# Transformer layer with state-space branch, causal and paged latent attention, and feed-forward

A Trainium2 kernel in Tile, and a series of changes to it. Each change is traced through the code, then its result is given.

The kernel runs one layer over 1024 prompt tokens and 64 new tokens, with fp32 operands split into high and low F32R parts so that TensorE matmuls keep their precision. In the paged part a loop over 128 pages loads rows through `page_load`, splits them, and forms scores in PSUM with `score`; every 16 pages complete one of 8 sequences. For each sequence a generator `chain(b)` computes the softmax and the weighted sum over 17 blocks, and it is resumed by `tick()` in between the page work, so several chains are in progress at once. PSUM tiles come from pools with few slots, such as the single `mA` and `mB` banks of `psM`, while many SBUF tiles come from an arena that starts with 38 slots. The code is issued under `tc.manual_schedule()`, and Tile derives the semaphores and the slot waits from the accesses.

## The inputs

The reference program's inputs, by name, type and shape:

~~~text
x_prompt: float32 [1, 1024, 1024]
x_sample: float32 [8, 8, 1024]
p_prompt: float32 [1, 1, 1024, 256]
p_sample: float32 [1, 8, 8, 256]
cache_ckv: float32 [1, 160, 128, 256]
cache_kpe: float32 [1, 160, 128, 32]
state_ssm_re: float32 [1, 8, 32, 64]
state_ssm_im: float32 [1, 8, 32, 64]
page_table: int32 [8, 16]
norm_attn_g: float32 [1, 1024]
w_in: float32 [1, 1024, 3232]
q_norm_g: float32 [1, 384]
w_uq: float32 [1, 384, 8, 96]
kv_norm_g: float32 [1, 256]
w_uk: float32 [1, 256, 8, 64]
w_uv: float32 [1, 256, 8, 64]
q_norm_nope_g: float32 [1, 64]
q_norm_rope_g: float32 [1, 16]
k_norm_nope_g: float32 [1, 64]
k_norm_rope_g: float32 [1, 16]
ssm_lam_re: float32 [1, 32, 64]
ssm_lam_im: float32 [1, 32, 64]
ssm_log_dt: float32 [1, 32]
ssm_b_re: float32 [1, 32, 64, 16]
ssm_b_im: float32 [1, 32, 64, 16]
ssm_c_re: float32 [1, 32, 16, 64]
ssm_c_im: float32 [1, 32, 16, 64]
ssm_d: float32 [1, 512]
w_glu: float32 [1, 512, 512]
w_branch_a: float32 [1, 512, 1024]
w_branch_b: float32 [1, 512, 1024]
w_out: float32 [1, 1024, 1024]
norm_ffn_g: float32 [1, 1024]
w_gate: float32 [1, 1024, 2816]
w_up: float32 [1, 1024, 2816]
w_down: float32 [1, 2816, 1024]
norm_ple_g: float32 [1, 1024]
w_ple_gate: float32 [1, 1024, 1024]
w_ple: float32 [1, 256, 1024]
~~~

## The kernel

This version passes the check below. Parts that the changes do not touch are left out, as marked.

~~~python
import math
from collections import deque
from contextlib import ExitStack
import numpy as np
import concourse.bass as bass
import concourse.tile as tile
from concourse import mybir
from concourse._compat import with_exitstack
F32 = mybir.dt.float32
F32R = mybir.dt.float32r
I32 = mybir.dt.int32
AF = mybir.ActivationFunctionType
ALU = mybir.AluOpType
AX = mybir.AxisListType
PSUM = bass.MemoryType.PSUM
DRAM = bass.MemoryType.DRAM
SEQ = 1024
NB = 8
NQ = 8
NS = NB * NQ
NT = SEQ + NS
CH = ((0, 368), (368, 728), (728, 1088))
TOK = [128 * i for i in range(8)] + [NT - 128]
NTT = 9
NCHK = NT // 8
NPC = SEQ // 8
NH = 8
NPAGE = 16
NBLK = NPAGE + 1
REC = 672
FT = 22
FBLK = (4, 4, 4, 4, 3, 3)
EPS = 1e-6
SCALE = 96 ** -0.5
NEG = -1e30
MAGIC = 12582912.0
TWO_PI = 6.283185005187988
N_SLOTS = 38
WRB = 2
SW0 = 11
WT = (5, 1, 6, 4, 9, 3, 1, 17, 11)
PVLAG = 3
WQ0 = 7
WS = 1
KY = (1, 2, 1, 2)
VQ = 1
SY = (2, 1, 2, 5, 3, 2)
SQE = 1
DPW = (6, 8, 4)
ZPRE = 10
CY = (1.5,)
CW = (1, 1, 2, 4, 3, 2, 1, 2, 2, 2, 3)
QKLAG = 2
WC = (4.5, 0.5, 0, 1)
ULAG = 2
AY = (5, 1, 1)
PPS = 2
QKORD = (7, 6, 5, 4, 2, 3, 1, 0)
PTN = 4
NYP = (1, 2, 2)
ORD = 'stp'
PPG = 4
LY = (1,)
LV = 2
PSL = 2
PLD = 9
NLAG = 3
NRING = 4
NLD = 2
HT2 = NT // 2
HT4 = NT // 4
U_FF = 53
U_DN = U_FF + 2 * (FT - 1)
PROD = ((1, "a", 1), (2, "b", 1), (6, "a", 0), (7, "a", 0), (5, "c", 1), (3, "c", 0), (4, "a", 0))
class Arena:
    def __init__(self, pool, n):
        self.q = deque()
        self.total = 0
        self.tags = {}
        self.live = {}
        self.n = 0
        self.grow(pool, n)
    def get(self, shape, dt=F32, name="t"):
# ... lines 84 to 88 left out
        t = tag[0].tile(list(shape), dt, name=nm, tag=tag[1])
# ... lines 90 to 92 left out
    def free(self, *ts):
        for t in ts:
            if isinstance(t, (list, tuple)):
                self.free(*t)
                continue
            tag, _ = self.tags.pop(id(t))
            del self.live[id(t)]
            self.q.append(tag)
    def grow(self, pool, n):
        for i in range(n):
            self.q.append((pool, f"s{self.total + i}"))
        self.total += n
def f(ap):
    return ap.bitcast(F32)
@with_exitstack
def body(ctx, tc, I, O):
    nc = tc.nc
    V, A, G, PE, SP = nc.vector, nc.scalar, nc.gpsimd, nc.tensor, nc.sync
    ctx.enter_context(tc.manual_schedule())
    cp = ctx.enter_context(tc.tile_pool(name="const", bufs=1))
    wp = ctx.enter_context(tc.tile_pool(name="wp", bufs=2))
    dr = ctx.enter_context(tc.tile_pool(name="dram", bufs=1, space=DRAM))
    cnt = [0]
    def T(pool, shape, dt=F32, name="c", tag=None, **k):
        cnt[0] += 1
        nm = f"{name}{cnt[0]}"
        return pool.tile(list(shape), dt, name=nm, tag=tag or nm, **k)
    cst = T(cp, list(I["cst"].shape), name="cst")
    col = 0
    def cslice(n):
        nonlocal col
        s = cst[:, col:col + n]
        col += n
        return s
# ... lines 127 to 147 left out
    NU = wsrc.shape[0]
    raws, his, los = {}, {}, {}
    nxt = {"load": 0, "split": 0, "blk": 0, "end": U_FF}
    def w_load():
        u = nxt["load"]
        if u < nxt["end"] and u < nxt["split"] + WRB:
            raws[u] = T(wp, [128, 8, 128], F32, "wr", tag="wr", bufs=WRB)
            SP.dma_start(raws[u], wsrc[u])
            nxt["load"] = u + 1
# ... lines 157 to 169 left out
    def w_block():
        b = nxt["blk"]
        nxt["blk"] = b + 1
        u, i = divmod(b, 8)
        if i == 0:
            while nxt["split"] <= min(u + 1, nxt["end"] - 1):
                w_split()
        return his[u][:, i, :], los[u][:, i, :]
    def w_unit():
        nxt["blk"] = -(-nxt["blk"] // 8) * 8
        w = w_block()
        u = nxt["blk"] // 8
        nxt["blk"] += 7
        return his[u].rearrange("p b c -> p (b c)"), los[u].rearrange("p b c -> p (b c)")
    side = []
    def spawn(gen, wait=0):
        side.append([gen, wait])
    def tick(n=1):
        for s in list(side):
            s[1] -= n
            if s[1] <= 0:
                try:
                    s[1] = next(s[0]) or 1
                except StopIteration:
                    side.remove(s)
    def drain():
        while side:
            tick(1000)
    sb = ctx.enter_context(tc.tile_pool(name="sb", bufs=1))
    S = Arena(sb, N_SLOTS)
    def split(hi, lo, x, g=None, leng=None):
        if g is None:
            A.activation(hi, x, AF.Copy)
            (leng or V).tensor_tensor(lo, x, f(hi), op=ALU.subtract)
        else:
            A.activation(hi, x, AF.Copy, scale=g)
            V.scalar_tensor_tensor(lo, x, g, f(hi), op0=ALU.mult, op1=ALU.subtract)
    def mm3(ps, xh, xl, first, last, w=None, chunks=CH, tk=True):
        wh, wl = w or w_block()
        for j, (a, b) in enumerate(((wh, xh), (wh, xl), (wl, xh))):
            for c, (c0, c1) in enumerate(chunks):
                PE.matmul(ps[c][:, :c1 - c0], a, b[:, c0:c1], start=first and j == 0, stop=last and j == 2)
        if tk:
            tick()
    def rsqrt(out, x, n, t1, t2):
        V.tensor_scalar(t1, x, 1.0 / n, EPS, op0=ALU.mult, op1=ALU.add)
        V.tensor_scalar(out.bitcast(I32), t1.bitcast(I32), -0.5, 1597463007.0, op0=ALU.mult, op1=ALU.add)
        for _ in range(3):
            V.tensor_tensor(t2, out, out, op=ALU.mult)
            V.scalar_tensor_tensor(t2, t2, -0.5, t1, op0=ALU.mult, op1=ALU.mult)
            V.scalar_tensor_tensor(out, t2, 1.5, out, op0=ALU.add, op1=ALU.mult)
    def small(shape, dt=F32):
        return T(cp, shape, dt, "sm", tag="sm%d" % int(np.prod(shape[1:])), bufs=2 if np.prod(shape[1:]) > 200 else 4)
    def token_sums(x, y=1):
        yield y
        p = m1()
        for t in range(NTT):
            PE.matmul(p[:, t * 2:t * 2 + 2], x[:, TOK[t]:TOK[t] + 128], ones[:, 0:2], start=True, stop=True)
        S.free(x)
        return p[:, :NTT * 2].rearrange("p (t n) -> p t n", n=2)
    def run(gen):
        try:
            while True:
                next(gen)
        except StopIteration as e:
            return e.value
# ... lines 236 to 244 left out
    def stats(acc, n, out, rb, y=(1, 1, 2)):
# ... lines 246 to 249 left out
        p = yield from token_sums(acc[0], y[1])
        rsqrt(out, p[:, :, 0], n, small([128, NTT]), small([128, NTT]))
        yield y[2]
        row_bcast(m1, out, rb)
    def sum_squares(k, x, acc):
        if k < 2:
            A.activation(acc[k], x, AF.Square)
        else:
            s = S.get([128, NT], name="sq")
            A.activation(s, x, AF.Square)
            V.tensor_tensor(acc[k % 2], acc[k % 2], s, op=ALU.add)
            S.free(s)
# ... lines 262 to 268 left out
    pM = ctx.enter_context(tc.tile_pool(name="psM", bufs=1, space=PSUM))
    psA = tc.tile_pool(name="psA", bufs=1, space=PSUM)
    pA = psA.__enter__()
    mi = [0]
    def d3():
        return [T(pA, [128, 512], F32, "d", tag="d", bufs=6) for _ in range(3)]
    def m1(tag=None):
        mi[0] += 1
        return T(pM, [128, 512], F32, "m", tag=tag or ("mA", "mB")[mi[0] % 2])
    onesr = T(cp, [128, 8], F32R, name="onesr")
    ind8r = T(cp, [128, 32], F32R, name="ind8r")
# ... lines 280 to 299 left out
    def u_raw(m):
        t = S.get([128, NT], name="ur")
        for c, (c0, c1) in enumerate(CH):
            A.activation(t[:, c0:c1], ps2[m][c][:, :c1 - c0], AF.Copy)
        uraw.append(t)
# ... lines 305 to 332 left out
    def mtile(evac):
        ps = d3()
        for k in range(8):
            mm3(ps, xh[k], xl[k], k == 0, k == 7)
        evac(ps)
    def ev_gate(m, dst):
        def ev(ps):
            t = S.get([128, NT], name="gt")
            for c, (c0, c1) in enumerate(CH):
                V.tensor_tensor(t[:, c0:c1], ps[c][:, :c1 - c0], Rb[:, c0:c1], op=ALU.mult)
            A.activation(t, t, AF.Sigmoid)
            G.dma_start(dst[m], t)
            S.free(t)
        return ev
    def u_store(m, src):
        t = S.get([128, 8, NCHK], name="u")
        for c, (c0, c1) in enumerate(CH):
            V.tensor_tensor(t[:, :, c0 // 8:c1 // 8].rearrange("p s j -> p j s"),
                            src[c].rearrange("p (j s) -> p j s", s=8),
                            Rb[:, c0:c1].rearrange("p (j s) -> p j s", s=8), op=ALU.mult)
        G.dma_start(uS[m].rearrange("p (s j) -> p s j", s=8), t)
        S.free(t)
    def ev_u(m):
        def ev(ps):
            if m == 2:
                for i in range(2):
                    u_store(i, [uraw[i][:, c0:c1] for c0, c1 in CH])
                    S.free(uraw[i])
            u_store(m, [ps[c][:, :c1 - c0] for c, (c0, c1) in enumerate(CH)])
        return ev
    Cab = S.get([128, 2, 32, 16], name="Cab")
    SP.dma_start(Cab, I["Cab"])
    SM = {}
    def ssm_tables():
# ... lines 367 to 369 left out
        def tiny(dt=F32):
            tn[0] += 1
            if dt is F32:
                return tp[(tn[0] - 1) // 32][:, (tn[0] - 1) % 32, :]
            return T(cp, [128, 32], dt, "tr")
        def tt(a, b, op, out=None):
            o = tiny() if out is None else out
            V.tensor_tensor(o, a, b, op=op)
            return o
        def frac(p):
            k = tiny()
            V.tensor_scalar(k, p, MAGIC, MAGIC, op0=ALU.add, op1=ALU.subtract)
            return tt(p, k, ALU.subtract)
        def fine_exp(out, x, sh):
            b = [S.get(sh, name="fe") for _ in range(4)]
            ki = S.get(sh, I32, name="fi")
            y, k, r, p = b
            V.tensor_scalar(y, x, -87.0, 88.0, op0=ALU.max, op1=ALU.min)
            V.tensor_scalar(k, y, 1.4426950408889634, MAGIC, op0=ALU.mult, op1=ALU.add)
            V.tensor_scalar(k, k, MAGIC, None, op0=ALU.subtract)
# ... lines 390 to 412 left out
        def ts(a, c):
            o = tiny()
            V.tensor_scalar(o, a, c, None, op0=ALU.mult)
            return o
# ... lines 417 to 431 left out
        def wrap():
            V.tensor_scalar(kk, ph, MAGIC, MAGIC, op0=ALU.add, op1=ALU.subtract)
            V.tensor_tensor(ph, ph, kk, op=ALU.subtract)
# ... lines 435 to 479 left out
        BB = S.get([128, 2, 32, 16], name="BB")
# ... lines 481 to 490 left out
    def ssm_block(q):
# ... lines 492 to 498 left out
        X = [S.get([128, 4, 9, 16], name="X") for _ in range(2)]
# ... lines 500 to 508 left out
        Y = S.get([128, 8, 8, 16], name="Y")
# ... lines 510 to 518 left out
        for hf in range(2):
            kp = S.get([16, 4, 240], name="kp")
            G.memset(kp[:, :, 0:112], 0.0)
            p = m1()
            for i in range(4):
                g = 4 * hf + i
# ... lines 525 to 530 left out
            if WS & 1:
                yield 1
            p = m1()
            for i in range(4):
                PE.transpose(p[:, i * 128:(i + 1) * 128], Y[:, 4 * hf + i].rearrange("p s c -> p (s c)"), ident)
# ... lines 536 to 558 left out
        for g in range(0, 8, 3):
            n = min(3, 8 - g)
            p = m1()
            for i in range(n):
                PE.matmul(p[:, i * NCHK:(i + 1) * NCHK], Mi[:, g + i, :], ug[:, g + i, :], start=True, stop=True)
# ... lines 564 to 567 left out
        yield WT[3]
        f3 = lambda x: x.rearrange("p g a b -> p g (a b)")
        vp = v[:, :, 0:NPC]
        def rot(src):
            V.tensor_tensor(f3(t1), src, f3(Tc), op=ALU.mult)
            V.tensor_tensor(f3(t2)[0:64], src[64:128], f3(Ts)[64:128], op=ALU.mult)
            V.tensor_tensor(f3(t2)[64:128], src[0:64], f3(Ts)[0:64], op=ALU.mult)
# ... lines 575 to 597 left out
        for g in range(0, 8, 3):
            n = min(3, 8 - g)
            p = m1()
            for i in range(n):
                o = p[:, i * NCHK:(i + 1) * NCHK]
# ... lines 603 to 628 left out
    def ssm_all():
        yield from ssm_tables()
        for q in range(4):
            yield from ssm_block(q)
        S.free(SM["st"], SM["ct"], SM["pw"], SM["pw2"], SM["BB"], spA, Cab)
        SP.dma_start(O["ssm"], fin)
# ... lines 635 to 642 left out
    def ev_kv(ps):
        t = S.get([128, NT], name="kvr")
        for c, (c0, c1) in enumerate(CH):
            V.tensor_tensor(t[:, c0:c1], ps[c][:, :c1 - c0], Rb[:, c0:c1], op=ALU.mult)
        kvr.append(t)
    def ev_kr(ps):
        for j in range(2):
            t = S.get([48, NT], name="kpr")
            for c, (c0, c1) in enumerate(CH):
                V.tensor_tensor(t[:, c0:c1], ps[c][64 * j:64 * j + 48, :c1 - c0], Rb[64 * j:64 * j + 48, c0:c1],
                                op=ALU.mult)
            kpr.append(t)
# ... lines 655 to 673 left out
    def q_stats():
        pq = yield from token_sums(qacc[0], 3)
        r2 = small([128, NTT])
        V.tensor_tensor(r2, Rt, Rt, op=ALU.mult)
        V.tensor_tensor(r2, r2, pq[:, :, 0], op=ALU.mult)
        rsqrt(F1, r2, 384, small([128, NTT]), small([128, NTT]))
        V.tensor_tensor(F1, F1, Rt, op=ALU.mult)
        V.tensor_tensor(F2, F1, F1, op=ALU.mult)
# ... lines 682 to 686 left out
    def kv_latent():
# ... lines 688 to 694 left out
        for k in range(2):
# ... lines 696 to 704 left out
            yield 2
            pc = m1()
            PE.transpose(pc[:, 0:128], c[:, NT - 128:NT], ident)
            kc = slice(128 * k, 128 * k + 128)
# ... lines 709 to 713 left out
    KR = {}
# ... lines 715 to 759 left out
    def head_sums(sqs, out, y):
# ... lines 761 to 768 left out
        yield y
        p = m1()
        for t in range(NTT):
            PE.transpose(p[:, t * 8:(t + 1) * 8], row[:, TOK[t]:TOK[t] + 128], ident[0:8, 0:8])
# ... lines 773 to 777 left out
    def sq_split(x, ind):
        k = x.shape[0]
        hl = [S.get([k, NT], F32R, "sq") for _ in range(2)]
        split(hl[0], hl[1], x)
        S.free(x)
        sqs.extend((y, ind) for y in hl)
# ... lines 784 to 799 left out
    def k_rows():
        for t0 in (0, 4):
            p = m1()
            for t in range(4):
                PE.transpose(p[0:8, t * 128:(t + 1) * 128], rk[:, t0 + t, :], ident)
            cs = slice(t0 * 128, t0 * 128 + 512)
            split(rkr[0][:, cs], rkr[1][:, cs], p[0:8])
    def rk_rows(t0, hx):
        p = m1()
        for j in range(2):
            PE.matmul(p, hx, rkr[j][:, t0 * 128:t0 * 128 + 512], start=j == 0, stop=j == 1)
        return p
    def k_scale(m):
        for t0 in (0, 4):
            cs = slice(t0 * 128, t0 * 128 + 512)
            V.tensor_tensor(Kraw[m][:, cs], Kraw[m][:, cs], rk_rows(t0, hxr[:, 128 * m:128 * m + 128]), op=ALU.mult)
# ... lines 816 to 828 left out
    HT = {}
# ... lines 830 to 863 left out
    def k_side():
        yield from head_sums(sqs, ssk, KY[0])
        rsqrt(rk, ssk, 96, small([128, NTT, 8]), small([128, NTT, 8]))
        yield KY[1]
        k_rows()
# ... lines 869 to 878 left out
    def first_pair():
        while not Qraw or not {"qrope", "k0"} <= flags:
            yield 1
        yield from pair_prep(0)
        flags.add("prep")
# ... lines 884 to 925 left out
    V.tensor_tensor(ssq, ssq, F2[:, :, None].to_broadcast(b98), op=ALU.mult)
    rsqrt(rq, ssq, 96, small([128, NTT, 8]), small([128, NTT, 8]))
    V.scalar_tensor_tensor(rq, rq, SCALE, F1[:, :, None].to_broadcast(b98), op0=ALU.mult, op1=ALU.mult)
    nrq = T(cp, [128, NTT, 8], name="nrq")
    V.tensor_scalar(nrq, rq, -1.0, None, op0=ALU.mult)
    psA.__exit__(None, None, None)
    psC = tc.tile_pool(name="psC", bufs=1, space=PSUM, reuse_waits="tile")
# ... lines 933 to 935 left out
    def p_set(j):
        P = [S.get([128, 1024], name="P") for _ in range(4)]
        Pa.append(P)
        Pt.append([P[0][:, 0:128], P[1][:, 0:256], P[2][:, 0:384], Px[:, 512 * j:512 * j + 512], P[2][:, 384:1024],
                   P[1][:, 256:1024], P[0][:, 128:1024], P[3][:, 0:1024]])
# ... lines 941 to 947 left out
    def values(t):
        p = T(pC, [128, 512], F32, "PT", tag="PT", bufs=2)
        for k in range(2):
            for j, (a, b) in enumerate(((ch, wuvh), (ch, wuvl), (cl, wuvh))):
# ... lines 952 to 959 left out
    def qk(h, i):
        Qh, Ql, Kh, Kl = HT[h]
        n = (i + 1) * 128
        s = T(pC, [128, 1024], F32, "S", tag="S", bufs=2)
        q0 = i * 128
        for c0 in range(0, n, 512):
# ... lines 966 to 968 left out
        PE.matmul(s[:, q0:q0 + 128], idr, cmr, start=False, stop=True)
        sm = T(cp, [128, 4], F32, "sm4", tag="sm4", bufs=8)
        V.tensor_reduce(sm[:, 0:1], s[:, :n], axis=AX.X, op=ALU.max)
        V.tensor_tensor(sm[:, 1:2], sm[:, 0:1], nrq[:, i, h:h + 1], op=ALU.mult)
        for _ in range(QKLAG):
            yield
        P = Pt[h % 2][i]
# ... lines 976 to 978 left out
    outs = {}
    def pv(h, g, kt):
        last = 4 * g + 3
        if kt == 0:
            outs[g] = m1("mA" if g == 1 else "mB")
        o = outs[g]
        c0 = max(kt - 4 * g, 0) * 128
        if h == NH - 1 and kt % 2:
            p = T(pC, [128, 1024], F32, "S", tag="S", bufs=2)[:, 0:512]
        else:
            p = T(pC, [128, 512], F32, "PT", tag="PT", bufs=2)
        for i in range(max(kt, 4 * g), last + 1):
            j = (i - 4 * g) * 128
            PE.transpose(p[:, j:j + 128], Pt[h % 2][i][:, kt * 128:(kt + 1) * 128], ident)
        hl = ptb[ptn[0] % PTN]
        ptn[0] += 1
        split(hl[:, 0, c0:], hl[:, 1, c0:], p[:, c0:])
        for _ in range(PVLAG):
            yield
        for j in range(2):
            PE.matmul(o[:, c0:], Vt[kt][:, h, :], hl[:, j, c0:], start=kt == 0 and j == 0, stop=kt == last and j == 1)
        if kt == last:
            yield
            t = S.get([64, 2, 512], name="bo")
            A.activation(t[:, 0], o[64:128], AF.Copy)
            V.tensor_tensor(t[:, 1], o[0:64], t[:, 0], op=ALU.add)
            SP.dma_start(boS[h // 2][64 * (h % 2):64 * (h % 2) + 64, g * 512:(g + 1) * 512], t[:, 1])
            S.free(t)
    def window(h):
        qs_ = [(3 * n + WC[0], qk(h + 1, n)) for n in QKORD] if h + 1 < NH else []
        ps_ = []
        for g in (1, 0):
            for kt in range(4 * g + 4):
                ps_.append((1.7 * (4 - max(kt - 4 * g, 0)) + WC[1], g, kt))
        ps_ = [(c, pv(h, g, kt)) for c, g, kt in ps_] if h >= 0 else [(24, values(t)) for t in range(8)]
        qt, pt_ = sum(c for c, _ in qs_) or 1, sum(c for c, _ in ps_) or 1
        qd = pd = 0.0
        while qs_ or ps_:
            if h < 0:
                if "prep" not in flags and not ps_:
                    tick()
                    continue
                isq = qs_ and "prep" in flags and (not ps_ or len(qs_) * VQ >= len(ps_))
            else:
                isq = qs_ and (not ps_ or (qd + qs_[0][0] * WC[2]) / qt <= (pd + ps_[0][0] * WC[3]) / pt_)
            if isq:
                c, g = qs_.pop(0)
                qd += c
            else:
                c, g = ps_.pop(0)[0:2]
                pd += c
            next(g)
            step()
            active.append(g)
            tick()
    active = deque()
    def step():
        for _ in range(len(active)):
            x = active.popleft()
            if next(x, active) is not active:
                active.append(x)
    npool = I["recT"].shape[0] // 128
    recN, recT = (I[k].rearrange("(n p) r -> n p r", p=128) for k in ("recN", "recT"))
    pti = T(cp, [1, 128], I32, name="pti")
    SP.dma_start(pti, I["pt"])
    NP = NB * NPAGE
    rawT, rawN = {}, {}
    ldn = [0]
    def page_load(n):
        while ldn[0] < min(n, NP):
            p = ldn[0]
            ldn[0] += 1
            reg = SP.value_load(pti[0:1, p:p + 1], min_val=0, max_val=npool - 1)
            if p % 2 == 0:
                rawT[p // 2] = S.get([128, 2, 416], name="rawT")
            if p % 4 == 0:
                rawN[p // 4] = S.get([128, 4, 256], name="rawN")
            SP.dma_start(rawT[p // 2][:, p % 2], recT[bass.ds(reg, 1)].rearrange("o p r -> (o p) r"))
            SP.dma_start(rawN[p // 4][:, p % 4], recN[bass.ds(reg, 1)].rearrange("o p r -> (o p) r"))
    def d_prep():
        wuk = S.get([128, 2, 512], name="wuk")
        SP.dma_start(wuk, I["wuk"])
        wT = [S.get([64, 4, 256], name="wukT") for _ in range(2)]
        for i in range(2):
            SP.dma_start(wT[i], I["wukT"][:, 4 * i:4 * i + 4])
        page_load(4)
        knew = T(cp, [128, 128], F32R, name="knew")
        A.activation(knew, kst, AF.Copy)
        V.tensor_tensor(knew[64:128], kst[64:128], f(knew)[64:128], op=ALU.subtract)
        p = T(pC, [128, 1024], F32, "S", tag="S", bufs=2)[:, 0:512]
        for h in range(NH):
            PE.transpose(p[:, h * 64:(h + 1) * 64], rq[64:128, 8, h:h + 1].to_broadcast([64, 128]), ident[64:128, 64:128])
        V.scalar_tensor_tensor(qs, qs, g_k96, p[0:96].rearrange("p (h t) -> p h t", h=8), op0=ALU.mult, op1=ALU.mult)
        yield DPW[1]
        qtil = S.get([128, 2, NB, NH, NQ], name="qtil")
        p2 = T(pC, [128, 1024], F32, "S", tag="S", bufs=2)
        for k in range(2):
            p = p2[:, 512 * k:512 * k + 512]
            for h in range(NH):
                PE.matmul(p[:, h * 64:h * 64 + 64], wT[h // 4][:, h % 4, k * 128:(k + 1) * 128], qs[0:64, h, :],
                          start=True, stop=True)
            yield 1
        for k in range(2):
            p = p2[:, 512 * k:512 * k + 512]
            A.activation(qtil[:, k].rearrange("p b h q -> p h b q"), p.rearrange("p (h b q) -> p h b q", h=8, b=8), AF.Copy)
        S.free(wT)
        wuA = S.get([128, 2, 2, 256], F32R, name="wuA")
        split(wuA[:, :, 0], wuA[:, :, 1], wuk[:, :, 0:256])
        yield 1
        WB = [S.get([128, 2, 384], F32R, "WB") for _ in range(2)]
        for k in range(2):
            split(WB[k][:, 0, 64:320], WB[k][:, 1, 64:320], wuk[:, k, 256:512])
        S.free(wuk)
        yield 1
        qrf = S.get([32, NB, NH, NQ], name="qrf")
        G.tensor_copy(qrf.rearrange("p b h q -> p h b q"), qs[64:96].rearrange("p h (b q) -> p h b q", b=8))
        qrs = S.get([128, NB, 64], F32R, name="qrs")
        qf = qrf.rearrange("p b h q -> p b (h q)")
        G.tensor_copy(qrs[0:32], qf)
        G.tensor_tensor(qrs[32:64], qf, f(qrs)[0:32], op=ALU.subtract)
        G.tensor_copy(qrs[64:96], f(qrs)[0:32])
        G.tensor_copy(qrs[96:128], f(qrs)[32:64])
        S.free(qrf)
        DP.update(wuA=wuA, WB=WB, qtil=qtil, qrs=qrs, knew=knew)
        yield DPW[2]
        DP.update(olat=S.get([128, 2, NH, NB, NQ], name="olat"))
        page_load(8)
        for g in range(PSL):
            pair_split(g)
    ppn = []
    tts, kss_ = {}, {}
    st_ = {}
    DP = {}
    nat, fold2 = [], []
    def nat_ring():
        A.activation(cnat[:, 0, 256:258], ones[:, 0:2], AF.Copy)
        for _ in range(NRING):
            n = S.get([128, 2, 2, 258], F32R, "nat")
            nat.append(n)
            for i in range(2):
                A.activation(n[:, 0, i, 256:258], ones[:, 0:2], AF.Copy)
        fold2.append(T(cp, [128, 128], name='fold2', tag='kst'))
        for i in range(2):
            V.tensor_copy(fold2[0][:, 64 * i:64 * i + 64], fold)
    def chain(b, q=1):
        s, ms, kss, _ = st_.pop(b)
        r, t1, t2 = (T(cp, [128, NPAGE, 8], name="rs", tag="rs%d" % i) for i in range(3))
        V.tensor_tensor(ms, ms, kss[:, :, None].to_broadcast([128, NPAGE, 8]), op=ALU.add)
        V.tensor_scalar(t1, ms, 1.0 / 96, EPS, op0=ALU.mult, op1=ALU.add)
        V.tensor_scalar(r.bitcast(I32), t1.bitcast(I32), -0.5, 1597463007.0, op0=ALU.mult, op1=ALU.add)
        for i in range(3):
            if i:
                yield CW[i - 1] * q
            V.tensor_tensor(t2, r, r, op=ALU.mult)
            V.scalar_tensor_tensor(t2, t2, -0.5, t1, op0=ALU.mult, op1=ALU.mult)
            V.scalar_tensor_tensor(r, t2, 1.5, r, op0=ALU.add, op1=ALU.mult)
        sv = s[:, 0:NPAGE].rearrange("p b (h q) -> p (b h) q", h=8)
        V.tensor_tensor(sv, sv, r.rearrange("p b h -> p (b h)")[:, :, None].to_broadcast([128, NPAGE * 8, 8]), op=ALU.mult)
        yield CW[2] * q
        mx = small([128, 64])
        mx1 = small([128, 64])
        V.tensor_reduce(mx1, s[:, 8:NBLK].rearrange("p b c -> p c b"), axis=AX.X, op=ALU.max)
        yield q
        V.tensor_reduce(mx, s[:, 0:8].rearrange("p b c -> p c b"), axis=AX.X, op=ALU.max)
        V.tensor_tensor(mx, mx, mx1, op=ALU.max)
        yield CW[3] * q
        p = m1("mA")
        PE.transpose(p[0:64, 0:128], mx, ident)
        m2 = small([64, 1])
        V.tensor_reduce(m2, p[0:64, 0:128], axis=AX.X, op=ALU.max)
        yield CW[4] * q
        p = m1("mA")
        PE.transpose(p[:, 0:64], m2.to_broadcast([64, 128]), ident[0:64, 0:64])
        V.tensor_tensor(s, s, p[:, None, 0:64].to_broadcast([128, NBLK, 64]), op=ALU.subtract)
        yield CW[5] * q
        A.activation(s, s, AF.Exp)
        yield CW[6]
        PP = []
        def weights(j):
            PP.append(S.get([128, 8, 128], F32R, "PP"))
            split(PP[j][:, :, 0:64], PP[j][:, :, 64:128], s[:, 8 * j:8 * j + 8], leng=G)
        weights(0)
        pn = ppn[b % 2]
        split(pn[:, 0:64], pn[:, 64:128], s[:, 16])
        yield CW[7]
        o = T(pD, [128, 512], F32, "c", tag="c", bufs=1) if b in (0, 2, 4) else m1("mB")
        def pv(i):
            if i < NPAGE:
                st, mv = PP[i // 8][:, i % 8], nat[(8 * b + i // 2) % NRING][:, :, i % 2]
            else:
                st, mv = pn, cnat
            for j in range(2):
                n = 258 - 2 * j
                PE.matmul(o[:, 0:n], st, mv[:, j, 0:n], start=i == 0 and j == 0, stop=i == NBLK - 1 and j == 1)
        for g in range(8 + NLAG):
            if g < 8:
                n = nat[(8 * b + g) % NRING]
                x = rawN[4 * b + g // 2][:, 2 * (g % 2):2 * (g % 2) + 2]
                split(n[:, 0, :, 0:256], n[:, 1, :, 0:256], x, leng=V if q > 1 and g % LV else G)
                if g % 2:
                    S.free(rawN.pop(4 * b + g // 2))
            if g == PPG:
                weights(1)
                S.free(s)
            if g >= NLAG:
                pv(2 * (g - NLAG))
                pv(2 * (g - NLAG) + 1)
                if g == NLAG + 3:
                    S.free(PP[0])
                if b == NB - 1 and g - NLAG >= 8 - NRING:
                    S.free(nat[(8 * b + g - NLAG) % NRING])
            yield LY[g % len(LY)] if q > 1 else NYP[g % len(NYP)]
        pv(NPAGE)
        S.free(PP[1])
        dn = small([128, 2])
        V.tensor_copy(dn, o[:, 256:258])
        yield CW[8]
        p = o[:, 384:512] if b < 5 else m1("mA")
        PE.matmul(p[:, 0:2], fold2[0], dn, start=True, stop=True)
        rs = small([128, 1])
        V.reciprocal(rs, p[:, 0:1])
        yield CW[9]
        ob = small([128, 256])
        A.activation(ob, o[:, 0:256], AF.Copy, scale=rs)
        yield CW[10]
        if b >= 5:
            p = m1("mA")
        for k in range(2):
            PE.matmul(p[:, k * 64:(k + 1) * 64], ob[:, k * 128:(k + 1) * 128], fold, start=True, stop=True)
        A.activation(DP["olat"][:, :, :, b, :], p[:, 0:128].rearrange("p (k h q) -> p k h q", k=2, h=8), AF.Copy)
    def pair_split(g):
        if g >= NP // 2:
            return
        b, i = divmod(2 * g, NPAGE)
        ra = rawT.pop(g)
        t = S.get([128, 2, 2, 256], F32R, "T")
        split(t[:, 0], t[:, 1], ra[:, :, 0:256])
        if i == 0:
            s = S.get([128, NBLK, 64], name="s")
            sk = small([128, 64])
            SP.dma_start(sk, I["smask"][:, 64 * b:64 * b + 64])
            st_[b] = (s, T(cp, [128, NPAGE, 8], name="ms", tag="ms", bufs=2), small([128, NPAGE]), sk)
            cs = slice(320 * (b % 2), 320 * (b % 2) + 64)
            for k in range(2):
                w = DP["WB"][k]
                split(w[:, 0, cs], w[:, 1, cs], DP["qtil"][:, k, b].rearrange("p h q -> p (h q)"))
        if g % 2 == 0:
            kss_[g // 2] = S.get([128, 4, 128], F32R, "ks")
        ks, kr = kss_[g // 2][:, 2 * (g % 2):2 * (g % 2) + 2], ra[:, :, 288:416]
        A.activation(ks, kr, AF.Copy)
        V.tensor_tensor(ks[64:128], kr[64:128], f(ks)[64:128], op=ALU.subtract)
        kq = T(cp, [128, 2, 32], name="kq", tag="kq", bufs=2)
        for j in range(2):
            A.activation(kq[:, j], ra[:, j, 256:288], AF.Square, accum_out=st_[b][2][:, i + j:i + j + 1])
        S.free(ra)
        tts[g] = t
    for h in range(-1, NH):
        if h == NH - 2:
            spawn(d_prep(), DPW[0])
        if h == NH - 1:
            S.free(Pa[0])
        window(h)
        if h < 0:
            drain()
            S.free(ch, cl)
            p_set(1)
            ptb.extend(S.get([128, 2, 512], F32R, "pt") for _ in range(PTN))
        if h + 1 < NH:
            S.free(HT[h + 1])
        if h < 5 and h % 2:
            spawn(pair_prep((h + 1) // 2 + 1), 1)
    while active:
        step()
    drain()
    S.free(Vt, Pa[1], Px, ptb)
    psC.__exit__(None, None, None)
    psD = tc.tile_pool(name="psD", bufs=1, space=PSUM, reuse_waits="tile")
    pD = psD.__enter__()
    def score(b, th, tl, kk, pa=None):
        p = T(pD, [128, 512], F32, "b", tag="b", bufs=3)
        wc = slice(64 * (b % 2), 64 * (b % 2) + 320)
        wq = slice(320 * (b % 2), 320 * (b % 2) + 64)
        qc = slice(256 * (b % 2), 256 * (b % 2) + 64)
        for k in range(2):
            for j, (a, w) in enumerate(((th, 0), (th, 1), (tl, 0))):
                first = k == 0 and j == 0
                st = a[:, k * 128:(k + 1) * 128]
                if pa is not None:
                    PE.matmul(pa, st, wuA[:, k, w], start=first, stop=k == 1 and j == 2)
                    PE.matmul(p[:, 0:320], st, WB[k][:, w, wc], start=first, stop=False)
                else:
                    PE.matmul(p[:, qc], st, WB[k][:, w, wq], start=first, stop=False)
        PE.matmul(p[:, qc], kk, qrs[:, b], start=False, stop=True)
        return p[:, qc], p[:, 64 - 64 * (b % 2):320 - 64 * (b % 2)]
    pas = {}
    def page(n):
        b, i = divmod(n, NPAGE)
        s, ms, _, sk = st_[b]
        t, ks = tts[n // 2], kss_[n // 4]
        if n % 2 == 0:
            pas[0] = T(pD, [128, 512], F32, "a", tag="a", bufs=2)
        pa = pas[0][:, 256 * (n % 2):256 * (n % 2) + 256]
        pq, pk = score(b, t[:, 0, i % 2], t[:, 1, i % 2], ks[:, i % 4], pa)
        if i % 2 == 1:
            S.free(tts.pop(n // 2))
        if i % 4 == 3:
            S.free(kss_.pop(n // 4))
        yield
        sq = sqb[n % 4]
        A.activation(sq[:, 0], pa, AF.Square)
        A.activation(sq[:, 1], pk, AF.Square)
        V.tensor_reduce(ms[:, i], sq.rearrange("p a (h d) -> p (a h) d", d=64), axis=AX.X, op=ALU.add)
        A.activation(s[:, i], pq, AF.Copy)
        if i == NPAGE - 1:
            pq, _ = score(b, cnew[:, 0].rearrange("p k t -> p (k t)"), cnew[:, 1].rearrange("p k t -> p (k t)"), knew)
            sv = s[:, 16].rearrange("p (h q) -> p h q", h=8)
            V.tensor_tensor(sv, pq.rearrange("p (h q) -> p h q", h=8),
                            rk[:, 8, :, None].to_broadcast([128, 8, 8]), op=ALU.mult)
            V.tensor_tensor(s[:, 16], s[:, 16], sk, op=ALU.add)
            spawn(chain(b) if b < NB - 1 else last_chain(), 1)
    zh, zl, bh, bl = [], [], [], []
    def load_split(src, hs, ls, n, nk=4):
        xs = []
        for k in range(nk):
            xs.append(S.get([128, NT], name="x"))
            SP.dma_start(xs[k], src[k])
        yield n
        for k in range(nk):
            hs.append(S.get([128, NT], F32R, "h"))
            ls.append(S.get([128, NT], F32R, "l"))
            split(hs[k], ls[k], xs[k])
            S.free(xs[k])
            yield 1
    peS = T(dr, [8, 128, NT], name="peS")
    def last_chain():
        yield from chain(NB - 1, CY[0])
        yield from d_end()
    def d_end():
        olat = DP["olat"]
        wuv = S.get([128, 2, 512], name="wuv")
        SP.dma_start(wuv, I["wuv"])
        yield 3
        p = m1()
        for h in range(NH):
            for k in range(2):
                PE.matmul(p[0:64, h * 64:(h + 1) * 64], wuv[:, k, h * 64:(h + 1) * 64],
                          olat[:, k, h].rearrange("p b q -> p (b q)"), start=k == 0, stop=k == 1)
        bos = S.get([64, 512], name="bos")
        A.activation(bos, p[0:64], AF.Copy)
        for h in range(NH):
            SP.dma_start(bx[h // 2][64 * (h % 2):64 * (h % 2) + 64, SEQ:NT], bos[:, h * 64:(h + 1) * 64])
        S.free(bos, wuv, olat)
        yield 3
        for k in range(4):
            split(bh[k][:, SEQ:NT], bl[k][:, SEQ:NT], bx[k][:, SEQ:NT])
        S.free(bx)
    bx = []
    def b_load():
        for k in range(4):
            bx.append(S.get([128, NT], name="x"))
            SP.dma_start(bx[k][:, 0:SEQ], boS[k][:, 0:SEQ])
        yield 6
        for k in range(4):
            bh.append(S.get([128, NT], F32R, "h"))
            bl.append(S.get([128, NT], F32R, "l"))
            split(bh[k][:, 0:SEQ], bl[k][:, 0:SEQ], bx[k][:, 0:SEQ])
            yield 2
    ppn.extend(T(cp, [128, 128], F32R, name="ppn", tag=t) for t in ("idr", "cmr"))
    wuA, WB, qrs, knew = (DP[k] for k in ("wuA", "WB", "qrs", "knew"))
    sqt = [S.get([128, 2, 2, 256], name="sqd") for _ in range(2)]
    nat_ring()
    sqb = [x[:, i] for x in sqt for i in range(2)]
    for n in range(NP):
        page_load(n + PLD)
        g = page(n)
        next(g)
        for o in ORD:
            if o == "p" and n % 2 == 0 or o == "P" and n % 2 == 1:
                pair_split(n // 2 + PSL)
            if o == "s":
                step()
            if o == "t":
                tick()
        active.append(g)
        if n == NP - ZPRE:
            spawn(load_split(zS, zh, zl, 2), 1)
    step()
# ... lines 1366 to 1368 left out
    psE = tc.tile_pool(name="psE", bufs=1, space=PSUM, reuse_waits="tile")
# ... lines 1370 to 1460 left out
    def x_load(n):
        for _ in range(n):
            xr.append(S.get([128, NT], name="x"))
            SP.dma_start(xr[-1], xS[len(xr) - 1])
# ... lines 1465 to 1472 left out
    def first_mm():
        ps = d3()
        for k in range(8):
            mm3(ps, uh[k], ul[k], k == 0, k == 7)
        return ps
    def first_scaled(ps, t):
        for c, (c0, c1) in enumerate(CH):
            V.tensor_tensor(t[:, c0:c1], ps[c][:, :c1 - c0], Rb[:, c0:c1], op=ALU.mult)
    def first_norm(m):
        V.scalar_tensor_tensor(xr[m], xr[m], g_ffn[:, m:m + 1], Rb, op0=ALU.mult, op1=ALU.mult)
# ... lines 1483 to 1499 left out
    def ff_load(t, what="gu"):
        if t < FT:
            if "g" in what:
                rg[t] = T(wp, [128, 8, 128], F32, "rg", tag="wr", bufs=WRB)
                SP.dma_start(rg[t], wsrc[U_FF + 2 * t - 2])
            if "u" in what:
                ru[t] = T(wp, [128, 8, 128], F32, "ru", tag="wh")
                SP.dma_start(ru[t], wsrc[U_FF + 2 * t - 1])
# ... lines 1508 to 1512 left out
        def put(i, x):
            w = W[t, i] = S.get([128, 2, 4, 128], F32R, "w")
            split(w[:, 0], w[:, 1], x)
# ... lines 1516 to 1543 left out
        def hi(i, x):
            o = S.get([128, 2, HT2], F32R, "o")
            A.activation(o[:, 0], x, AF.Copy)
            ops[i].append(o)
        def lo(i, p, x):
            o = ops[i][p]
            V.tensor_tensor(o[:, 1], x, f(o)[:, 0], op=ALU.subtract)
# ... lines 1551 to 1587 left out
    def upto(gen, i):
        while next(gen) != i:
            pass
# ... lines 1591 to 1631 left out
    for t in range(1, FT):
        start, last = t == 1, t == FT - 1
        bank = {}
        for i in "abc":
            bank[i] = [T(pA, [128, 512], F32, "d", tag="d", bufs=6)[:, 0:HT4] for _ in range(2)]
        a, b, c_ = bank["a"], bank["b"], bank["c"]
        P = S.get([128, 2, HT2], name="P")
# ... lines 1639 to 1713 left out
    def norm_in(k, x, g):
        h = S.get([128, NT], F32R, "xh")
        l = S.get([128, NT], F32R, "xl")
        split(h, l, x, g[:, k:k + 1])
        xh.append(h)
        xl.append(l)
        sumsq(k, x, V if k > 5 else G)
# ... lines 1721 to 1741 left out
    def pe_load():
        if len(pe) < 8:
            t = S.get([128, NT], name="pe")
            SP.dma_start(t, peS[len(pe)])
            pe.append(t)
    def gate_mm(m):
        ps = d3()
        for k in range(8):
            mm3(ps, xh[k], xl[k], k == 0, k == 7)
        return ps
# ... lines 1752 to 1773 left out
def _consts():
# ... lines 1775 to 1794 left out
    cols.append(np.tile(j[None], (128, 1)))
    cols.append(p[:, None])
    m = np.full((128, NB, NH, NQ), NEG)
    for b in range(NB):
        for t in range(NQ):
            m[64 + b * NQ + t, b, :, t:] = 0.0
    cst = np.concatenate(cols, 1).astype(np.float32)
    pos = np.concatenate([np.arange(SEQ), np.tile(2048 + np.arange(NQ), NB)]).astype(np.float32)
    inv = np.float32(10000.0) ** (-np.arange(16, dtype=np.float32) / np.float32(16))
    ang = (pos[:, None] * inv[None, :]).astype(np.float64)
    cos = np.tile(np.cos(ang).T, (8, 1)).astype(np.float32)
    sin = np.tile(np.sin(ang).T, (8, 1)).astype(np.float32)
    hexp = (np.arange(8)[:, None] == np.arange(512)[None] // 64).astype(np.float32)
    return cst, np.stack([cos, sin]), m.reshape(128, -1).astype(np.float32), hexp
def _blocks(w, ncols=128):
    k, m = w.shape
    return w.reshape(k // 128, 128, m // 128, 128).transpose(2, 0, 1, 3).reshape(-1, 128, 128)
def _pack(i):
# ... lines 1813 to 1847 left out
    a["wukT"] = np.ascontiguousarray(i["w_uk"][0].transpose(2, 1, 0))
    g = lambda n: i[n][0]
    cols = [g("norm_attn_g").reshape(8, 128).T, g("norm_ffn_g").reshape(8, 128).T, g("norm_ple_g").reshape(8, 128).T,
            g("q_norm_g").reshape(3, 128).T, g("kv_norm_g").reshape(2, 128).T]
# ... lines 1852 to 1855 left out
    cols.append(np.tile(qr_g, 8)[:, None])
    cols.append(np.tile(kr_g, 8)[:, None])
    cols.append(np.tile(g("q_norm_nope_g"), 2)[:, None])
    cols.append(np.tile(g("k_norm_nope_g"), 2)[:, None])
    cols.append(g("ssm_d").reshape(4, 128).T)
    a["gains"] = np.ascontiguousarray(cat(cols, 1))
    dup = lambda x, y: cat([x, y], 0)
    lr, li = g("ssm_lam_re").T, g("ssm_lam_im").T
    ld = np.tile(g("ssm_log_dt")[None, :], (128, 1))
# ... lines 1865 to 1876 left out
    kT = np.tile(kp.transpose(0, 2, 1), (1, 4, 1))
# ... lines 1878 to 1880 left out
_DRAM_OUTS = {"y": (8, 128, NT), "ckv": (2, 128, NT), "kpe": (2, 16, NT), "ssm": (128, 32, 9)}
def kernel(**inputs):
# ... lines 1883 to 1886 left out
    for name, a in _pack(inputs).items():
        arrays[f"in_{name}_dram"] = a
        ins[name] = nc.dram_tensor(f"in_{name}_dram", a.shape, mybir.dt.from_np(a.dtype), kind="ExternalInput").ap()
    for name, shape in _DRAM_OUTS.items():
        outs[name] = nc.dram_tensor(f"out_{name}_dram", shape, F32, kind="ExternalOutput").ap()
# ... lines 1892 to 1899 left out
    c = np.ascontiguousarray
    return (c(y[:SEQ])[None], c(y[SEQ:]).reshape(NB, NQ, 1024),
            c(ckv[:SEQ])[None, None], c(kpe[:SEQ])[None, None],
            c(re[:1])[None], c(im[:1])[None],
            c(ckv[SEQ:]).reshape(1, NB, NQ, 256), c(kpe[SEQ:]).reshape(1, NB, NQ, 32),
            c(re[1:])[None], c(im[1:])[None])
~~~

## The check

Each version is built for the chip and then run in the instruction-level simulator with its race detector on. The run must end, and the outputs must be finite and agree with the reference within bounds. A version can fail by a data race (a PSUM bank conflict among them), a semaphore race, a deadlock, NaN or inf, wrong values, a read of memory that it has not written, or a refusal by the build. The simulator fills memory that was never written with NaN and refuses most reads of bytes that still belong to an earlier tile. Tile gives a tile its slot at its first write; tiles of one tag take their slots in the order in which the code first writes them, while other ready work may be reordered; a deadlock over slots is found when the kernel is built.

## Change 1, to the kernel above

~~~diff
--- before.py
+++ after.py
@@ -1193,7 +1193,7 @@
         dn = small([128, 2])
         V.tensor_copy(dn, o[:, 256:258])
         yield CW[8]
-        p = o[:, 384:512] if b < 5 else m1("mA")
+        p = m1("mA")
         PE.matmul(p[:, 0:2], fold2[0], dn, start=True, stop=True)
         rs = small([128, 1])
         V.reciprocal(rs, p[:, 0:1])
~~~

The change makes `chain` place the denominator product in a tile from `m1("mA")` for every `b`, so that for `b < 5` the closing `fold` matmuls write that same tile. Two things are to be checked: whether no other `mA` tile is first written between the `fold2[0]` matmul and the copy into `DP["olat"]`, and whether `reciprocal` reads `p[:, 0:1]` before the `fold` matmuls overwrite it.

The page loop calls `tick()` once per page, and `chain(b)` starts 16 pages after the chain before it. Adding up the waits of `chain` with `q=1`, the transpose of `mx` into an `mA` tile falls at tick 9, the `fold2[0]` matmul at 37 and the closing `fold` matmuls at 42. For `b < 5` one tile `p` now spans ticks 37 to 42. `chain(2)` starts 32 ticks after `chain(0)`, so its `PE.transpose(p[0:64, 0:128], mx, ident)` comes at 41, inside that span.

`psM` has `bufs=1`. The transpose waits for the one `mA` slot, held by the `p` of `chain(0)`. That slot is released after the copy into `DP["olat"]`, which needs the `fold` matmuls of tick 42. Those stand behind the transpose on TensorE, where, as the Trainium skill states under "TensorE: Matmul & The Clock Gate", matmuls start in program order. The circle is closed.

`V.reciprocal(rs, p[:, 0:1])` is issued at 37, and the `fold` matmuls read `ob`, which is scaled by `rs`. The second place is in order; the kernel deadlocks at the first.

Verdict: it deadlocks.

Result: the version deadlocked.

~~~text
DeadlockException: Deadlock detected!
Tile m747_8340 (needed by I-8341, InstMatmult from kernel.py::1146) is waiting for a slot of tag 'mA' of pool 'psM' (bufs=1); all of that tag's slots are held by m736_8173.
Tile rawT_449_8518 (needed by I-8519, InstDMACopy from kernel.py::1056) is waiting for a slot of tag 's22' of pool 'sb' (bufs=1); all of that tag's slots are held by T_436_8216.
If the tiles on a line above must be live at the same time, raise bufs= for their tag or give some of them another tag.
  line 1892, in kernel: with tile.TileContext(nc) as tc:
~~~

## Change 2, to the kernel above

~~~diff
--- before.py
+++ after.py
@@ -1136,11 +1136,7 @@
         V.tensor_tensor(sv, sv, r.rearrange("p b h -> p (b h)")[:, :, None].to_broadcast([128, NPAGE * 8, 8]), op=ALU.mult)
         yield CW[2] * q
         mx = small([128, 64])
-        mx1 = small([128, 64])
-        V.tensor_reduce(mx1, s[:, 8:NBLK].rearrange("p b c -> p c b"), axis=AX.X, op=ALU.max)
-        yield q
-        V.tensor_reduce(mx, s[:, 0:8].rearrange("p b c -> p c b"), axis=AX.X, op=ALU.max)
-        V.tensor_tensor(mx, mx, mx1, op=ALU.max)
+        V.tensor_reduce(mx, s.rearrange("p b c -> p c b"), axis=AX.X, op=ALU.max)
         yield CW[3] * q
         p = m1("mA")
         PE.transpose(p[0:64, 0:128], mx, ident)
@@ -1161,7 +1157,10 @@
         pn = ppn[b % 2]
         split(pn[:, 0:64], pn[:, 64:128], s[:, 16])
         yield CW[7]
-        o = T(pD, [128, 512], F32, "c", tag="c", bufs=1) if b in (0, 2, 4) else m1("mB")
+        bank_c = lambda: T(pD, [128, 512], F32, "c", tag="c", bufs=1)
+        bank_b = lambda: m1("mB")
+        o = (bank_c if b in (0, 2, 4) else bank_b)()
+        other = bank_b if b in (0, 2, 4) else bank_c if b < NB - 1 else (lambda: m1("mA"))
         def pv(i):
             if i < NPAGE:
                 st, mv = PP[i // 8][:, i % 8], nat[(8 * b + i // 2) % NRING][:, :, i % 2]
@@ -1193,7 +1192,7 @@
         dn = small([128, 2])
         V.tensor_copy(dn, o[:, 256:258])
         yield CW[8]
-        p = o[:, 384:512] if b < 5 else m1("mA")
+        p = m1("mA")
         PE.matmul(p[:, 0:2], fold2[0], dn, start=True, stop=True)
         rs = small([128, 1])
         V.reciprocal(rs, p[:, 0:1])
@@ -1201,8 +1200,7 @@
         ob = small([128, 256])
         A.activation(ob, o[:, 0:256], AF.Copy, scale=rs)
         yield CW[10]
-        if b >= 5:
-            p = m1("mA")
+        p = m1("mA")
         for k in range(2):
             PE.matmul(p[:, k * 64:(k + 1) * 64], ob[:, k * 128:(k + 1) * 128], fold, start=True, stop=True)
         A.activation(DP["olat"][:, :, :, b, :], p[:, 0:128].rearrange("p (k h q) -> p k h q", k=2, h=8), AF.Copy)
~~~

The change replaces the two-part maximum in `chain` with one `tensor_reduce`, takes separate `mA` tiles for the denominator and the closing `fold` product, and selects `o` through lambdas. Two things are to be checked: whether `mx` covers all `NBLK` blocks of `s`, and whether each `mA` tile has its last read issued before `chain` yields to code that can take another.

`s` has the shape `[128, NBLK, 64]` with `NBLK` 17. The new `tensor_reduce` takes `s.rearrange("p b c -> p c b")` and runs along all 17 blocks, where the removed pair covered `0:8` and `8:NBLK`, 8 + 9. A maximum does not depend on grouping, so `mx` is the same. `chain` is spawned after `s[:, 16]` has received its mask, and blocks 0 to 15 are scaled through `sv` before the reduction.

`chain` now takes four `mA` tiles. The transpose of `mx` is read by the `tensor_reduce` into `m2` before `yield CW[4]`; the transpose of `m2` by the subtraction before `yield CW[5]`; the `fold2[0]` product by `reciprocal` before `yield CW[9]`; the `fold` product by the copy into `DP["olat"]` before the generator ends.

With the shorter waits those last two come at ticks 36 and 41, and the `mx` transpose of the chain started 32 ticks later comes at 40, between them. For its slot it waits only for the `reciprocal` of tick 36, issued earlier, and the closing product of tick 41 waits in turn for the `tensor_reduce` of tick 40. The selected lambda is called at once, so `o` keeps its tags, and `other` is never called.

Verdict: it passes the check.

Result: the version passed the check.

## Change 3, on top of change 2

~~~diff
--- before.py
+++ after.py
@@ -1157,10 +1157,7 @@
         pn = ppn[b % 2]
         split(pn[:, 0:64], pn[:, 64:128], s[:, 16])
         yield CW[7]
-        bank_c = lambda: T(pD, [128, 512], F32, "c", tag="c", bufs=1)
-        bank_b = lambda: m1("mB")
-        o = (bank_c if b in (0, 2, 4) else bank_b)()
-        other = bank_b if b in (0, 2, 4) else bank_c if b < NB - 1 else (lambda: m1("mA"))
+        o = T(pD, [128, 512], F32, "c", tag="c", bufs=1) if b in (0, 2, 4) else m1("mB")
         def pv(i):
             if i < NPAGE:
                 st, mv = PP[i // 8][:, i % 8], nat[(8 * b + i // 2) % NRING][:, :, i % 2]
@@ -1192,7 +1189,7 @@
         dn = small([128, 2])
         V.tensor_copy(dn, o[:, 256:258])
         yield CW[8]
-        p = m1("mA")
+        p = o[:, 384:512]
         PE.matmul(p[:, 0:2], fold2[0], dn, start=True, stop=True)
         rs = small([128, 1])
         V.reciprocal(rs, p[:, 0:1])
~~~

The change writes the selection of `o` inline again and puts the denominator product in `o[:, 384:512]` for every `b`, keeping the separate `mA` tile for the closing product. Two things are to be checked: whether the `start=True` matmul into that slice leaves `o[:, 0:256]` intact for `ob`, and whether each `mB` tile `o` is last read before another `mB` tile is first written.

`o` is 512 fp32 columns, one 2 KiB bank. The `pv` matmuls write columns 0 to 257 and end with `pv(NPAGE)` before `yield CW[8]`; the denominator matmul writes columns 384 and 385. The Trainium skill's page "PSUM — Partial Sum Buffer" states that the opening matmul of a group clears the bank's `has_written` bits and not its data. Nothing accumulates into `o` afterwards, so `o[:, 0:256]` keeps its sums for `ob`.

Counted in ticks with `q=1`, the first `pv` writes `o` at 21, the denominator matmul and `reciprocal` come at 36, and `ob` is copied at 38. After `b` 1 and 3 the next `mB` chain starts 32 ticks later and first writes at 53. After `b` 5, `chain(6)` first writes at 16 + 21 = 37, one tick before `ob`. That matmul waits, but `ob` is a ScalarE copy that needs only `o` and `rs`, and both come from TensorE work of tick 36 or earlier. The closing product goes to an `mA` tile, so no later TensorE write to `o` exists. The wait ends with the copy, and no circle forms; the kernel above has the same order, with 38 before 39. `chain(7)` starts at least 16 ticks after `chain(6)`, and its waits with `q=1.5` put its first `pv` at 16 + 27 = 43 or later, after `ob`.

Verdict: it passes the check.

Result: the version passed the check.

## Change 4, on top of change 3

~~~diff
--- before.py
+++ after.py
@@ -1189,7 +1189,7 @@
         dn = small([128, 2])
         V.tensor_copy(dn, o[:, 256:258])
         yield CW[8]
-        p = o[:, 384:512]
+        p = m1("mA")
         PE.matmul(p[:, 0:2], fold2[0], dn, start=True, stop=True)
         rs = small([128, 1])
         V.reciprocal(rs, p[:, 0:1])
@@ -1197,7 +1197,8 @@
         ob = small([128, 256])
         A.activation(ob, o[:, 0:256], AF.Copy, scale=rs)
         yield CW[10]
-        p = m1("mA")
+        if b >= 5:
+            p = m1("mA")
         for k in range(2):
             PE.matmul(p[:, k * 64:(k + 1) * 64], ob[:, k * 128:(k + 1) * 128], fold, start=True, stop=True)
         A.activation(DP["olat"][:, :, :, b, :], p[:, 0:128].rearrange("p (k h q) -> p k h q", k=2, h=8), AF.Copy)
~~~

The change moves the denominator product to a tile from `m1("mA")` and takes a second one for the closing `fold` product only when `b >= 5`. Two things are to be checked: whether `reciprocal` reads `p[:, 0:1]` before the `fold` matmuls write those columns, and whether for `b < 5` no other `mA` tile is first written while `p` is held across the yields.

`V.reciprocal(rs, p[:, 0:1])` is issued right after the `fold2[0]` matmul. The `fold` matmuls that overwrite those columns take `ob` as their stationary operand, and `ob` is copied with `scale=rs`. The data dependency through `rs` puts the read before the overwrite, so this place holds.

For `b < 5` the same `p` is now held across `yield CW[9]` and `yield CW[10]`. Each page gives one tick, and the waits of `chain` put the `mx` transpose at tick 8, the `fold2[0]` matmul at 36 and the `fold` matmuls at 41. Chains start 16 ticks apart: `chain(0)` at page 16 and `chain(2)` at page 48. The `p` of `chain(0)` is therefore first written at page 52 and its `fold` matmuls come at page 57, while `chain(2)` issues `PE.transpose(p[0:64, 0:128], mx, ident)` into a new `mA` tile at page 56.

The tag has one slot. The transpose waits for `p` to be released, the release waits for the copy into `DP["olat"]`, the copy waits for the `fold` matmuls, and these are behind the transpose in TensorE's program order. None of these can move.

Verdict: it deadlocks.

Result: the version deadlocked.

~~~text
DeadlockException: Deadlock detected!
Tile m742_8293 (needed by I-8294, InstMatmult from kernel.py::1142) is waiting for a slot of tag 'mA' of pool 'psM' (bufs=1); all of that tag's slots are held by m730_8126.
Tile rawT_449_8514 (needed by I-8515, InstDMACopy from kernel.py::1056) is waiting for a slot of tag 's22' of pool 'sb' (bufs=1); all of that tag's slots are held by rawT_435_8185.
If the tiles on a line above must be live at the same time, raise bufs= for their tag or give some of them another tag.
  line 1888, in kernel: with tile.TileContext(nc) as tc:
~~~

## Change 5, on top of change 3

~~~diff
--- before.py
+++ after.py
@@ -1189,7 +1189,7 @@
         dn = small([128, 2])
         V.tensor_copy(dn, o[:, 256:258])
         yield CW[8]
-        p = o[:, 384:512]
+        p = m1("mA")
         PE.matmul(p[:, 0:2], fold2[0], dn, start=True, stop=True)
         rs = small([128, 1])
         V.reciprocal(rs, p[:, 0:1])
~~~

The change moves the denominator product in `chain` from `o[:, 384:512]` to its own tile from `m1("mA")`, with the closing `fold` product still taking another such tile. Two things are to be checked: whether the denominator tile's last read is issued before `yield CW[9]`, and whether `o[:, 0:256]` is read into `ob` before another tile of the tag that holds `o` is first written.

`V.reciprocal(rs, p[:, 0:1])` follows the `fold2[0]` matmul with no `yield` between them, and after `yield CW[9]` the code uses `rs`, an SBUF tile. The closing `p = m1("mA")` is likewise written and copied into `DP["olat"]` without a yield. In ticks these two tiles fall at 36 and 41. The `mx` transpose of the chain started 32 ticks later takes `mA` at 40, between them, and for its slot waits only for the `reciprocal` issued at 36. Each wait on the single `mA` slot points backward, so this place holds.

`o` is first written at tick 21 and copied into `ob` at 38. Its tag is `c` for `b` 0, 2 and 4, whose chains start 32 ticks apart, so the next first write is at 53; the same distance separates `b` 1, 3 and 5 on `mB`. `chain(6)` follows `chain(5)` by 16 and first writes `mB` at 37. That `pv` matmul waits for `ob`, a ScalarE copy whose inputs `o` and `rs` depend on TensorE work of tick 36 or earlier. No TensorE instruction behind the waiting matmul touches the old `o`, so the wait ends; the kernel above has the same order, with 38 before 39. `chain(7)` starts at least 16 ticks after `chain(6)`, and its waits with `q=1.5` put its first `pv` at 16 + 27 = 43 or later, after `ob`.

Verdict: it passes the check.

Result: the version passed the check.
